# A change to a kernel

A Trainium2 kernel in raw Bass. Each change is traced through the code before it is run; then its result is given, and at the end why.

## The inputs

From the reference program:

~~~python
D_MODEL = 1024
BATCH = 1
SEQ = 256
DEPTH = 1
CHUNK = 64
RNN_WIDTH = 1024
RNN_BLOCKS = 16
RNN_BLOCK_DIM = RNN_WIDTH // RNN_BLOCKS
CONV_WIDTH = 4
LRU_C = 8.0
FOX_HEADS = 16
FOX_HEAD_DIM = 64
FOX_WIDTH = FOX_HEADS * FOX_HEAD_DIM
QUERY_BLOCK = 128
N_BRANCHES = 2
IN_COLS = 2 * RNN_WIDTH + 3 * FOX_WIDTH + FOX_HEADS + N_BRANCHES * D_MODEL
N_EXPERTS = 32
TOP_K = 4
D_FF = 1024
SWIGLU_LIMIT = 7.0
SWIGLU_ALPHA = 1.702
RMS_EPS = 1e-6
kernel_name = "hybrid_rglru_fox_moe_block"
_drawn_inputs = setup_inputs
def setup_inputs(seed: int = 0) -> dict:
    key = jax.random.key(seed)
    ks = jax.random.split(key, 24)
    f32 = jnp.float32
    nrm = lambda k, shape, scale: jax.random.normal(k, shape, f32) * scale
    u = jax.random.uniform(ks[9], (RNN_WIDTH,), f32, 0.9, 0.999)
    sig_l = u ** (1.0 / LRU_C)
    lru_lambda = jnp.log(sig_l) - jnp.log1p(-sig_l)
    return {
        "x": nrm(ks[0], (BATCH, SEQ, D_MODEL), 1.0),
        "g_mix": 1.0 + nrm(ks[1], (D_MODEL,), 0.02),
        "w_in": nrm(ks[2], (D_MODEL, IN_COLS), D_MODEL ** -0.5),
        "conv_w": nrm(ks[3], (CONV_WIDTH, RNN_WIDTH), CONV_WIDTH ** -0.5),
        "conv_b": nrm(ks[4], (RNN_WIDTH,), 0.01),
        "w_rg": nrm(ks[5], (RNN_BLOCKS, RNN_BLOCK_DIM, RNN_BLOCK_DIM), RNN_BLOCK_DIM ** -0.5),
        "b_rg": nrm(ks[6], (RNN_WIDTH,), 0.01),
        "w_ig": nrm(ks[7], (RNN_BLOCKS, RNN_BLOCK_DIM, RNN_BLOCK_DIM), RNN_BLOCK_DIM ** -0.5),
        "b_ig": nrm(ks[8], (RNN_WIDTH,), 0.01),
        "lru_lambda": lru_lambda,
        "b_f": 2.0 + nrm(ks[10], (FOX_HEADS,), 0.1),
        "w_lru_out": nrm(ks[11], (RNN_WIDTH, D_MODEL), RNN_WIDTH ** -0.5),
        "w_fox_out": nrm(ks[12], (FOX_WIDTH, D_MODEL), FOX_WIDTH ** -0.5),
        "w_o": nrm(ks[13], (D_MODEL, D_MODEL), D_MODEL ** -0.5),
        "g_ffn": 1.0 + nrm(ks[14], (D_MODEL,), 0.02),
        "w_router": nrm(ks[15], (D_MODEL, N_EXPERTS), D_MODEL ** -0.5),
        "b_router": nrm(ks[16], (N_EXPERTS,), 0.01),
        "w_gate_up": nrm(ks[17], (N_EXPERTS, D_MODEL, 2 * D_FF), D_MODEL ** -0.5),
        "b_gate_up": nrm(ks[18], (N_EXPERTS, 2 * D_FF), 0.01),
        "w_down": nrm(ks[19], (N_EXPERTS, D_FF, D_MODEL), D_FF ** -0.5),
        "b_down": nrm(ks[20], (N_EXPERTS, D_MODEL), 0.01),
        "g_final": 1.0 + nrm(ks[21], (D_MODEL,), 0.02),
    }
def setup_inputs(seed=0):
    import zlib
    import numpy as np
    out = dict(_drawn_inputs(seed))
    spreads = {}
    factors = {'b_rg': 26.616, 'b_ig': 25.74, 'b_gate_up': 8.0, 'b_down': 8.0, 'g_final': 20.972}
    for name, (base, spread) in spreads.items():
        noise = np.random.default_rng([zlib.crc32(name.encode()), seed]).standard_normal(out[name].shape)
        drawn = base * np.exp(spread * noise) if base else spread * noise
        out[name] = __import__('jax').numpy.asarray(drawn.astype(out[name].dtype))
    for name, factor in factors.items():
        out[name] = (out[name] * factor).astype(out[name].dtype)
    return out
~~~

## The kernel

This version passes the check below. Parts that the changes do not touch are left out, as marked.

~~~python
import math
from contextlib import ExitStack
import numpy as np
import concourse.bass as bass
from concourse import mybir
F32 = mybir.dt.float32
F32R = mybir.dt.float32r
I32 = mybir.dt.int32
ALU = mybir.AluOpType
ACT = mybir.ActivationFunctionType
AX = mybir.AxisListType
P = 128
S, D = 256, 1024
TT = S // P
KT = D // P
HEADS, HD = 16, 64
F_REST, F_ROWS = 96, 112
N_EXP, TOP_K, FF = 32, 4, 1024
CONV = 4
RMS_EPS = 1e-6
LRU_C = 8.0
LIMIT, ALPHA = 7.0, 1.702
MASKED = -1e30
BIG = 3.0e38
CC = 256
CHUNK = 2048
MIX_RING = 8
SLOTS = 64
ROUNDS = S // SLOTS
PAIRS = N_EXP // 2
GU_CHUNKS, DN_CHUNKS = KT, KT // 2
EXP_CHUNKS = GU_CHUNKS + DN_CHUNKS
ALL_CHUNKS = N_EXP * EXP_CHUNKS
C_LRU, C_K, C_Q, C_V, C_LG, C_GL, C_GF, C_WL, C_WF, C_WO = (4 * i for i in range(10))
MIX_CHUNKS = 40
W_IN_COL = {C_LRU: 0, C_K: 3072, C_Q: 2048, C_V: 4096, C_LG: 1024, C_GL: 5136, C_GF: 6160}
F_COL = 5120
assert MIX_CHUNKS % MIX_RING == 0
def together(e0):
    return [(e, c) for lo, hi in ((0, GU_CHUNKS), (GU_CHUNKS, EXP_CHUNKS)) for e in (e0, e0 + 1) for c in range(lo, hi)]
ORDER = together(0) + [(e, c) for e in range(2, N_EXP - 2) for c in range(EXP_CHUNKS)] + together(N_EXP - 2)
PLACE = {ec: q for q, ec in enumerate(ORDER)}
SCRATCH = 1024
N_PLACES = 23
PAIR_AT = [1, 3, 5, 7, 9, 21, 19, 11, 13, 15, 17]
SINGLES = 12
QUAD_AT = [7, 19, 11, 15, 1]
FIRST = [0] + [p + i for p in PAIR_AT for i in range(2)]
QUAD_FROM, QUAD_TO = EXP_CHUNKS * 8, EXP_CHUNKS * (N_EXP - 4)
def plan():
    loads = [(h, 1, FIRST[h % N_PLACES]) for h in range(N_PLACES + 1 + SINGLES)]
    for turn, h in enumerate(range(N_PLACES + 1 + SINGLES, QUAD_FROM, 2)):
        loads.append((h, 2, PAIR_AT[(turn + SINGLES // 2) % len(PAIR_AT)]))
    for turn, h in enumerate(range(QUAD_FROM, ALL_CHUNKS, 4)):
        p = QUAD_AT[turn % len(QUAD_AT)]
        loads += [(h, 4, p)] if h < QUAD_TO else [(h, 2, p), (h + 2, 2, p + 2)]
    h, _, p = loads.pop()
    return loads + [(h, 1, p), (h + 1, 1, p + 1)]
LOADS = plan()
BY_HALVES = range(N_PLACES - 4, N_PLACES)
AFTER, COUNT, LOAD_OF, PLACE_OF, TOTAL = [], [], {}, {}, [0] * N_PLACES
_last = {}
for _i, (_h, _n, _p) in enumerate(LOADS):
    AFTER.append(max((_last.get(_p + _m, -1) for _m in range(_n))))
    TOTAL[_p] += 2 if _i in BY_HALVES else 1
    COUNT.append(TOTAL[_p])
    for _m in range(_n):
        _last[_p + _m] = _h + _m
        LOAD_OF[_h + _m], PLACE_OF[_h + _m] = _i, _p + _m
EARLY = {20: 0, 24: 1, 32: 2, 36: 3}
NVEC = 72
V_GMIX, V_CONVW, V_CONVB, V_BRG, V_BIG, V_LAM, V_GFFN = 0, 8, 40, 48, 56, 64, 72
def hybrid_block(nc, x, g_mix, w_in, conv_w, conv_b, w_rg, b_rg, w_ig, b_ig, lru_lambda, b_f,
                 w_lru_out, w_fox_out, w_o, g_ffn, w_router, b_router, w_gate_up, b_gate_up,
                 w_down, b_down, g_final, out):
    ctx = ExitStack()
    with ctx:
        def sb(name, shape, dt=F32):
            return ctx.enter_context(nc.sbuf_tensor(name, shape, dt))
        def bank(name):
            return ctx.enter_context(nc.psum_tensor(name, [P, 512], F32))
        def sem(name):
            return ctx.enter_context(nc.semaphore(name))
        def alias(name, shape, dt, at):
            return nc.alloc_sbuf_tensor_at(name, shape, dt, offset=at)
        BUF = 4 * CHUNK
        PADDED = 4 * KT * (S + CONV - 1)
# ... lines 88 to 90 left out
        def take(n=BUF):
            at = where[0]
            where[0] += n
            return at
        def room(name, n):
            sb(name, [P, n // 4])
            return nc.sbuf_base - n
# ... lines 98 to 112 left out
        XC = alias("XC", [P, KT, S], F32, xc_at)
        r_at, i_at = at["r"], at["i"]
        R = alias("R", [P, KT, S], F32, r_at)
        I = alias("I", [P, KT, S], F32, i_at)
        y_hi = alias("y_hi", [P, KT, S], F32R, r_at)
        y_lo = alias("y_lo", [P, KT, S], F32R, i_at)
        LG = alias("LG", [P, KT, S], F32, lg_at)
        Q = alias("Q", [P, KT, S], F32, q_at)
        K = alias("K", [P, KT, S], F32, k_at)
        V = alias("V", [P, TT, D], F32, v_at)
        gl_at = take()
        GL = alias("GL", [P, KT, S], F32, gl_at)
        GF = alias("GF", [P, KT, S], F32, lp_at)
        probs_at = room("probs", 2 * 4 * 2 * 3 * P)
        L = alias("L", [P, 2, 3 * P], F32, probs_at)
        PT = alias("PT", [P, 2, 3 * P], F32, probs_at + 4 * 2 * 3 * P)
# ... lines 129 to 149 left out
        def flat(t):
            return t[:, :, :].rearrange("p a b -> p (a b)")
# ... lines 152 to 165 left out
        def as_read(t):
            return t.rearrange("q t (m i n) -> q t m i n", m=2, i=4)
# ... lines 168 to 170 left out
        slot = [alias(f"slot{i}", [P, CHUNK], F32, p) for i, p in enumerate(place_at)]
# ... lines 172 to 176 left out
        def strips(c):
            return as_read(x2)[:, :, c // 2, :, c % 2 * 64:c % 2 * 64 + 64]
        def h2T_at(k):
            return x_sb[:, k % 2, k // 2 * S:(k // 2 + 1) * S] if k < KT - 2 else h2T_tail[:, k % 2, :]
# ... lines 181 to 191 left out
        actT = gate.rearrange("p (j h s) -> p j h s", h=2, s=SLOTS)
        actT_late = alias("actT_late", [P, 512], F32, bias_at)[:, :].rearrange("p (j h s) -> p j h s", h=2, s=SLOTS)
        Y = flat(x_sb)[:, 1536:2048]
# ... lines 195 to 201 left out
        EW = N_EXP + TOP_K
# ... lines 203 to 211 left out
        acc_pair = [ctx.enter_context(nc.psum_tensor(n, [P, 1024], F32)) for n in ("s", "pt")]
        ps, (pt, po) = ([both[:, 0:512], both[:, 512:1024]] for both in acc_pair)
        ga, gb = bank("ga"), bank("gb")
# ... lines 215 to 221 left out
        loaded = [sem(f"slot{i}_loaded") for i in range(N_PLACES)]
# ... lines 223 to 229 left out
        chunk_done = sem("chunk_done")
# ... lines 231 to 247 left out
                             "pt_ready", "o_psum", "o_evac"))
        sumsq2, sumsq2_ready, rms2, bgu_part_ready, bgu_split, rest_row_ready, h2T_psum, h2T_ready, router_psum, neg_top, exp_top, mask_ready, pos_psum = (
            sem(n) for n in ("sumsq2", "sumsq2_ready", "rms2", "bgu_part_ready", "bgu_split", "rest_row_ready", "h2T_psum", "h2T_ready", "router_psum", "neg_top",
                             "exp_top", "mask_ready", "pos_psum"))
        comb_ready, maxp_ready, maxT_psum, flag_ready = (
            sem(n) for n in ("comb_ready", "maxp_ready", "maxT_psum", "flag_ready"))
        sel_first, gathered_early, first_by_act, first_by_dve = sem("sel_first"), sem("gathered_early"), sem("first_by_act"), sem("first_by_dve")
        sel_ready, selw_ready, onehot_ready, gathered, hga_ready, hgb_ready, gate_ready, up_ready, sig_ready, glu_ready, act_ready = (
            sem(n) for n in ("sel_ready", "selw_ready", "onehot_ready", "gathered", "hga_ready", "hgb_ready", "gate_ready",
                             "up_ready", "sig_ready", "glu_ready", "act_ready"))
        selw_transposed, selwt_ready, act_transposed, actT_ready, y_ready, scattered = (
            sem(n) for n in ("selw_transposed", "selwt_ready", "act_transposed", "actT_ready", "y_ready",
                             "scattered"))
        moe_round = sem("moe_round")
        bdn_split, table_sets, h2T_last, marked = sem("bdn_split"), sem("table_sets"), sem("h2T_last"), sem("marked")
        sumsq3, rms3, final_ready, out_stored = (sem(n) for n in ("sumsq3", "rms3", "final_ready", "out_stored"))
        block = ctx.enter_context(nc.Block())
        def mixer_chunk_src(c):
            g = c // 4 * 4
            if g == C_V:
                pair, half = divmod(c - g, 2)
                col = W_IN_COL[g] + pair * 2 * CC
                return w_in[half * D // 2:(half + 1) * D // 2, col:col + 2 * CC].rearrange("(k p) n -> p k n", p=P)
            if g in W_IN_COL:
                w, col = w_in, W_IN_COL[g] + (c - g) * CC
            else:
                w, col = {C_WL: w_lru_out, C_WF: w_fox_out, C_WO: w_o}[g], (c - g) * CC
            return w[:, col:col + CC].rearrange("(k p) n -> p k n", p=P)
        @block.sync
        def _(sp):
            for t in range(TT):
                sp.dma_start(x_sb[:, t, :], x[0, t * P:(t + 1) * P, :]).then_inc(x_loaded[t], 16)
            def load_src(e, c, n):
                if c < GU_CHUNKS:
                    rows, i0 = w_gate_up[bass.ds(e, 1), c // 4 * 4 * P:(c // 4 + 1) * 4 * P, :], c % 4
                else:
                    j, i0 = divmod(c - GU_CHUNKS, 2)
                    rows = w_down[bass.ds(e, 1), 4 * j * P:4 * (j + 1) * P, :]
                return rows.rearrange("e (p i) n -> p (e i n)", i=4)[:, i0 * CHUNK:(i0 + n) * CHUNK]
            def mix_split(c):
                sp.wait_ge(lo_front_ready, c + 1)
                sp.wait_ge(lo_back_ready, c + 1)
            free_after = {mix_at[i]: (lambda c=MIX_CHUNKS - MIX_RING + i: mix_split(c)) for i in range(MIX_RING)}
            free_after[at["spare"]] = free_after[at["spare2"]] = lambda: None
            free_after[lg_at] = lambda: sp.wait_ge(ylru_ready, 1)
            free_after[k_at] = lambda: sp.wait_ge(s_psum, HEADS)
            free_after[v_at] = lambda: sp.wait_ge(o_psum, HEADS)
            free_after[q_at] = lambda: (sp.wait_ge(o_hi_ready, 2), sp.wait_ge(o_lo_ready, 2))
            free_after[hl_at] = lambda: sp.wait_ge(chunk_done, C_WF + 4)
            free_after[lp_at] = lambda: sp.wait_ge(merged_ready, 5)
            free_after[xc_at] = lambda: (sp.wait_ge(m_hi_ready, 5), sp.wait_ge(m_lo_ready, 5))
            free_after[whi_at[0]] = free_after[wlo_at[0]] = lambda: sp.wait_ge(chunk_done, MIX_CHUNKS - 1)
            def load_expert(load):
                h, n, p = LOADS[load]
                e, c = ORDER[h]
                if AFTER[load] < 0:
                    free_after[place_at[p]]()
                else:
                    sp.wait_ge(chunk_done, MIX_CHUNKS + AFTER[load] + 1)
                to = {1: slot, 2: pairs, 4: quads}[n][p]
                if n < 4 or c < GU_CHUNKS:
                    sp.dma_start(to[:, :], load_src(e, c, n)).then_inc(loaded[p], 16)
                else:
                    sp.dma_start(to[:, :].rearrange("p (m x) -> p m x", m=2),
                                 w_down[bass.ds(e, 1), :, :].rearrange("e (m p i) n -> p (e m) (i n)", m=2, p=P)).then_inc(loaded[p], 16)
            for c in range(MIX_CHUNKS):
                if c == 4:
# ... lines 315 to 332 left out
                        for h in range(2):
                            sp.dma_start(bd[HD * h:HD * h + HD, :, HD * h:HD * h + HD], heads[h]).then_inc(gatew_loaded, 16)
            load_expert(len(EARLY))
            for i in range(4):
                sp.dma_start(bgu_raw[i * N_EXP:(i + 1) * N_EXP, :].rearrange("e (q n) -> e q n", q=2),
                             b_gate_up.rearrange("e (q h n) -> h e q n", q=2, h=2)[i // 2]).then_inc(late_loaded, 16)
            for i in range(4):
                sp.dma_start(bdn_raw[i * N_EXP:(i + 1) * N_EXP, :], b_down[:, i // 2 * 512:(i // 2 + 1) * 512]).then_inc(late_loaded, 16)
            for load in range(len(EARLY) + 1, BY_HALVES[0]):
                load_expert(load)
            for part in range(2):
                if part == 0:
                    sp.wait_ge(half_chunk, 3)
                else:
                    sp.wait_ge(chunk_done, MIX_CHUNKS)
                for load in BY_HALVES:
                    h, _, p = LOADS[load]
                    cols = slice(part * CHUNK // 2, (part + 1) * CHUNK // 2)
                    sp.dma_start(slot[p][:, cols], load_src(*ORDER[h], 1)[:, cols]).then_inc(loaded[p], 16)
            for load in range(N_PLACES, len(LOADS)):
                load_expert(load)
            sp.wait_ge(chunk_done, MIX_CHUNKS + N_PLACES + 1)
            sp.dma_start(gfin_b, g_final.rearrange("(a n) -> a n", a=1).broadcast_to([P, D])).then_inc(gfin_loaded, 16)
            sp.wait_ge(flag_ready, 1)
            over = sp.value_load(flag_i[0:1, 0:1], min_val=0, max_val=1)
            with sp.If(over > 0):
                sp.wait_ge(chunk_done, MIX_CHUNKS + ALL_CHUNKS)
                with sp.Fori(1, ROUNDS) as r:
                    with sp.Fori(0, N_EXP) as e:
                        for c in range(EXP_CHUNKS):
                            sp.wait_ge(chunk_done, r * ALL_CHUNKS + e * EXP_CHUNKS + (MIX_CHUNKS + c - EXP_CHUNKS + 1))
                            sp.dma_start(slot[spill + c][:, :], load_src(e, c, 1)).then_inc(loaded[spill + c], 16)
            sp.end_ifs()
            for t in range(TT):
                for h in range(2):
                    sp.wait_ge(final_ready, 2 * t + h + 1)
                    sp.dma_start(out[0, t * P:(t + 1) * P, h * 512:(h + 1) * 512],
                                 yo[:, t, h * 512:(h + 1) * 512]).then_inc(out_stored, 16)
            sp.wait_ge(out_stored, 16 * TT * 2)
        @block.gpsimd
        def _(g):
            steps = [0]
            def link(ins):
                steps[0] += 1
                ins.then_inc(gp_step, 1)
                g.wait_ge(gp_step, steps[0])
# ... lines 379 to 418 left out
        def _(act):
            steps = [0]
            def link(ins):
                steps[0] += 1
                ins.then_inc(act_step, 1)
                act.wait_ge(act_step, steps[0])
# ... lines 425 to 435 left out
            def evac(c):
                g, j = c // 4 * 4, c % 4
                act.wait_ge(chunk_done, c + 1)
                src = pj[c % 2][:, :].rearrange("p (a s) -> p a s", a=2)
                if g == C_V:
# ... lines 441 to 449 left out
            def split(c):
                act.wait_ge(mix_loaded[c % MIX_RING], 16 * (c // MIX_RING + 1))
                if c >= 2:
                    act.wait_ge(chunk_done, c - 1)
                act.activation(w_hi[c % 2][:, :, :], mix[c % MIX_RING].rearrange("p (k n) -> p k n", k=KT),
                               ACT.Identity).then_inc(hi_ready, 1)
            def after_chunk(c):
                if c + 2 < MIX_CHUNKS:
                    split(c + 2)
                if c < C_WL:
                    evac(c)
            def first_tap(c):
                act.wait_ge(pad_ready, 1)
                act.wait_ge(act_evac, c + 1)
                for j in (2 * c, 2 * c + 1):
                    act.activation(XC[:, j, :], lru_pad[:, j, 0:S], ACT.Identity, scale=vec[:, V_CONVW + j:V_CONVW + j + 1],
                                   bias=vec[:, V_CONVB + j:V_CONVB + j + 1]).then_inc(tap_ready, 1)
# ... lines 467 to 475 left out
            split(2)
            act.wait_ge(chunk_done, 1)
            act.activation(lru_pad[:, 0, CONV - 1:], pj[0][:, 0:S], ACT.Identity)
            act.activation(lru_pad[:, 1, CONV - 1:], gb[:, 0:S], ACT.Identity).then_inc(act_evac, 1)
            act.wait_ge(hT_lo_ready, 4)
            for j in range(KT):
# ... lines 482 to 547 left out
            for j in range(3):
                after_chunk(C_WF + j)
                act.wait_ge(chunk_done, C_WF + j + 1)
                act.wait_ge(merged_ready, j + 1)
                act.activation(y_hi[:, 2 * j:2 * j + 2, :], mg[:, 2 * j:2 * j + 2, :], ACT.Identity).then_inc(m_hi_ready, 1)
# ... lines 553 to 597 left out
            def hg_copy(p):
                act.wait_ge(gathered, p * 2 + 1)
                for k in range(KT // 2):
                    ins = act.activation(hg[:, k, :, :], ga[:, k * P:(k + 1) * P].rearrange("p (i s) -> p i s", i=2), ACT.Identity,
                                         scale=gain[:, k // 4, k % 4:k % 4 + 1])
                ins.then_inc(hga_ready, 1)
            def sigmoid_of(n):
                act.wait_ge(gate_ready, n + 1)
                act.activation(sig, gate, ACT.Sigmoid, scale=ALPHA).then_inc(sig_ready, 1)
            def actT_copy(n, to=actT, src=pj[0]):
                act.wait_ge(act_transposed, n + 1)
                act.activation(to, src[:, :].rearrange("p (j h s) -> p j h s", h=2, s=SLOTS), ACT.Identity).then_inc(actT_ready, 1)
            def selWT_copy(p, src=pj[1]):
                act.wait_ge(selw_transposed, p + 1)
                act.activation(selWT, src[:, :].rearrange("p (i n) -> p i n", i=2), ACT.Identity).then_inc(selwt_ready, 1)
            def Y_copy(n, chunks=None):
                act.wait_ge(chunk_done, n * EXP_CHUNKS + (MIX_CHUNKS + EXP_CHUNKS) if chunks is None else chunks)
                act.activation(Y, gb[:, :], ACT.Identity).then_inc(y_ready, 1)
            def first_copy(j, ready):
                for k in (2 * j, 2 * j + 1):
                    ins = act.activation(hg[:, k, :, :], quarter_bank[j][:, k % 2 * P:(k % 2 + 1) * P].rearrange("p (i s) -> p i s", i=2),
                                         ACT.Identity, scale=gain[:, k // 4, k % 4:k % 4 + 1])
                    ins.then_inc(ready, 1)
# ... lines 621 to 647 left out
            actT_copy(N_EXP - 1)
            act.wait_ge(chunk_done, MIX_CHUNKS + ALL_CHUNKS - DN_CHUNKS)
            act.activation(Y, gb[:, :], ACT.Identity).then_inc(y_ready, 1)
            act.wait_ge(flag_ready, 1)
            over = act.value_load(flag_i[0:1, 0:1], min_val=0, max_val=1)
# ... lines 653 to 666 left out
            act.end_ifs()
            act.activation(stat[:, 60:61], epsc[:, 0:1], ACT.Sqrt).then_inc(rms3, 1)
            act.wait_ge(gfin_loaded, 16)
            for t in range(TT):
                act.wait_ge(scattered, TT * N_EXP - 1 + t)
                act.activation(junk[t], acc_pair[t][:, :], ACT.Square, accum_out=stat[:, 62 + t:63 + t]).then_inc(sumsq3, 1)
                act.wait_ge(sumsq3, t + 1)
                act.activation(stat[:, 64 + t:65 + t], stat[:, 62 + t:63 + t], ACT.Sqrt, scale=1.0 / D,
                               bias=epsc[:, 0:1]).then_inc(rms3, 1)
        @block.vector
        def _(dve):
            v = nc.vector
            steps = [0]
            def link(ins):
                steps[0] += 1
                ins.then_inc(dve_step, 1)
                dve.wait_ge(dve_step, steps[0])
# ... lines 684 to 694 left out
            for t in range(TT):
                v.tensor_scalar(xs[:, t, :], x_sb[:, t, :], stat[:, 4 + t:5 + t], None, ALU.mult).then_inc(xs_ready, 1)
            v.memset(lru_pad[:, :, 0:CONV - 1], 0.0).then_inc(pad_ready, 1)
            dve.wait_ge(vec_psum, 1)
# ... lines 699 to 701 left out
            def split_lower(c):
                dve.wait_ge(hi_ready, c + 1)
                src = mix[c % MIX_RING].rearrange("p (k n) -> p k n", k=KT)
                for half, ready in ((slice(0, KT // 2), lo_front_ready), (slice(KT // 2, KT), lo_back_ready)):
                    v.tensor_tensor(w_lo[c % 2][:, half, :], src[:, half, :], w_hi[c % 2][:, half, :].bitcast(F32),
                                    ALU.subtract).then_inc(ready, 1)
# ... lines 708 to 733 left out
            def half_log1p_start(e, y, w, q):
                link(v.tensor_scalar(w, e, 2.0, None, ALU.add))
                link(v.reciprocal(w, w))
                link(v.tensor_tensor(y, e, w, ALU.mult))
                link(v.tensor_tensor(w, y, y, ALU.mult))
                link(v.tensor_scalar(q, w, 1.0 / 15.0, None, ALU.mult))
            def half_log1p_end(y, w, q):
                for k in (13, 11, 9, 7, 5, 3):
                    link(v.scalar_tensor_tensor(q, q, 1.0 / k, w, ALU.add, ALU.mult))
                link(v.scalar_tensor_tensor(q, q, 1.0, y, ALU.add, ALU.mult))
            def decay(j):
                dve.wait_ge(ri_ready, 2 * j + 1)
                v.tensor_scalar(R[:, j, :], R[:, j, :], lam[:, 0, j:j + 1], None, ALU.mult).then_inc(loga_ready, 1)
# ... lines 747 to 791 left out
            def merge_lru(c):
                dve.wait_ge(gl_ready, 1)
                dve.wait_ge(chunk_done, C_WL + c + 1)
                v.tensor_tensor(mg[:, 2 * c:2 * c + 2, :], pj[c % 2][:, :].rearrange("p (a s) -> p a s", a=2),
                                GL[:, 2 * c:2 * c + 2, :], ALU.mult).then_inc(dve_evac, 1)
# ... lines 797 to 882 left out
            def build_onehot(p):
                v.tensor_tensor(onehot[:, :, :], pick[:, bass.ds(p * 2, 2)].unsqueeze(2).broadcast_to([P, 2, P]),
                                same_half[:, :].unsqueeze(1).broadcast_to([P, 2, P]), ALU.mult).then_inc(onehot_ready, 1)
# ... lines 886 to 894 left out
            def add_last(t):
                v.tensor_tensor(strips(3)[:, t, :, :].rearrange("q i n -> q n i"),
                                x_sb[:, t, 3 * CC:].rearrange("q (n i) -> q n i", i=4),
                                pj[1 - t][:, t * CC:(t + 1) * CC].rearrange("q (n i) -> q n i", i=4), ALU.add).then_inc(x2_last, 1)
            def copy_h2T(t):
                dve.wait_ge(h2T_psum, 4 + 2 * t)
                cols = slice(t * P, (t + 1) * P)
                v.tensor_copy(h2T_tail[:, :, cols], acc[1][1][:, :].rearrange("p (a b) -> p a b", a=2)[:, :, cols]).then_inc(h2T_last, 1)
            def sum_squares(t):
                dve.wait_ge(sumsq2, TT * 3 + t + 1)
                v.tensor_reduce(stat[:, 20 + t:21 + t], stat[:, 48 + 4 * t:52 + 4 * t], AX.X, ALU.add).then_inc(sumsq2_ready, 1)
            def rms_inverse(t):
                dve.wait_ge(rms2, t + 1)
                link(v.reciprocal(stat[:, 26 + t:27 + t], stat[:, 22 + t:23 + t]))
            def logits(t):
                dve.wait_ge(router_psum, t + 1)
                link(v.scalar_tensor_tensor(lg[:, t, TOP_K:], (ga, gb)[t][:, 0:N_EXP], stat[:, 26 + t:27 + t],
                                            brt[:, :], ALU.mult, ALU.add))
                link(v.max(top8[:, t, :], lg[:, t, :]))
            def mask(t):
                link(v.match_replace(rep[:, t, :], top8[:, t, :], lg[:, t, :], -BIG))
                v.tensor_tensor(msk[:, t, :], rep[:, t, TOP_K:], lg[:, t, TOP_K:], ALU.not_equal).then_inc(mask_ready, 1)
            def negate_top(t):
                v.tensor_scalar(stat[:, 30 + t:31 + t], top8[:, t, TOP_K:TOP_K + 1], -1.0, None, ALU.mult).then_inc(neg_top, 1)
            def positions(t):
                dve.wait_ge(mask_ready, t + 1)
                dve.wait_ge(pos_psum, t + 1)
                link(v.scalar_tensor_tensor(pos[:, t, :], pos_at[t], 1.0, msk[:, t, :], ALU.add, ALU.mult))
# ... lines 923 to 938 left out
            def combine_weights():
                dve.wait_ge(exp_top, TT)
                link(v.tensor_tensor(expw[:, :, :], expw[:, :, :], msk[:, :, :], ALU.mult))
                link(v.reduce_sum(stat[:, 32:34], expw[:, :, :], AX.X))
                link(v.reciprocal(stat[:, 34:36], stat[:, 32:34]))
                v.tensor_tensor(comb, expw[:, :, :], stat[:, 34:36].unsqueeze(2).broadcast_to([P, TT, N_EXP]), ALU.mult).then_inc(comb_ready, 1)
                dve.wait_ge(comb_ready, 1)
            def find_overflow():
                dve.wait_ge(maxT_psum, 1)
                link(v.reduce_max(flag[0:1, 0:1], po[0:1, 0:P], AX.X))
                link(v.tensor_scalar(flag[0:1, 1:2], flag[0:1, 0:1], float(SLOTS) + 0.5, None, ALU.is_gt))
                v.tensor_copy(flag_i[0:1, 0:1], flag[0:1, 1:2]).then_inc(flag_ready, 1)
            def select(p, t):
                for i in range(2):
                    e = 2 * p + i
                    ins = v.tensor_scalar(sel[:, t, i, :], iota[:, 0, :], pos[:, t, e:e + 1], stat[:, 26 + t:27 + t], ALU.is_equal,
                                          ALU.mult)
                return ins
            def build_sel(p):
                select(p, 0)
                select(p, 1).then_inc(sel_ready, 1)
            def weigh_sel(p):
                for t in range(TT):
                    for i in range(2):
                        e = 2 * p + i
                        ins = v.tensor_scalar(selW[:, t, i, :].rearrange("p (u s) -> p u s", u=2), iota[:, :, :], pos[:, t, e:e + 1],
                                              comb[:, t, e:e + 1], ALU.is_equal, ALU.mult)
                ins.then_inc(selw_ready, 1)
            def build_sel_at(p, marks):
                v.tensor_tensor(sel, iota[:, :, :].unsqueeze(1).broadcast_to([P, TT, 2, SLOTS]),
                                pos[:, :, bass.ds(p * 2, 2)].unsqueeze(3).broadcast_to([P, TT, 2, SLOTS]),
                                ALU.is_equal).then_inc(marked, 1)
                dve.wait_ge(marked, marks + 1)
                v.tensor_tensor(sel.rearrange("p t i s -> p t (i s)"), sel.rearrange("p t i s -> p t (i s)"),
                                stat[:, 26:28].unsqueeze(2).broadcast_to([P, TT, P]), ALU.mult).then_inc(sel_ready, 1)
            def weigh_sel_at(p, marks):
                wide = [P, 2, 2, SLOTS]
                halves = [selW[:, t, :, :].rearrange("p i (u s) -> p i u s", u=2) for t in range(TT)]
                for t in range(TT):
                    v.tensor_tensor(halves[t], iota[:, :, :].unsqueeze(1).broadcast_to(wide),
                                    pos[:, t, bass.ds(p * 2, 2)].unsqueeze(2).unsqueeze(3).broadcast_to(wide),
                                    ALU.is_equal).then_inc(marked, 1)
                dve.wait_ge(marked, marks + 3)
                for t in range(TT):
                    ins = v.tensor_tensor(halves[t], halves[t],
                                          comb[:, t, bass.ds(p * 2, 2)].unsqueeze(2).unsqueeze(3).broadcast_to(wide), ALU.mult)
                ins.then_inc(selw_ready, 1)
            def hg_copy(p):
                dve.wait_ge(gathered, p * 2 + 2)
                v.tensor_tensor(hg[:, KT // 2:, :, :].rearrange("p i e s -> p i (e s)"),
                                gb[:, :].rearrange("p (i n) -> p i n", i=4),
                                gain[:, 1, :].unsqueeze(2).broadcast_to([P, KT // 2, P]), ALU.mult).then_inc(hgb_ready, 1)
            def glu_of(n, chunks=None):
                dve.wait_ge(chunk_done, n * EXP_CHUNKS + (MIX_CHUNKS + GU_CHUNKS) if chunks is None else chunks)
                v.tensor_scalar(gate, pj[0][:, :], LIMIT, None, ALU.min).then_inc(gate_ready, 1)
                v.tensor_scalar(up, pj[1][:, :], LIMIT, -LIMIT, ALU.min, ALU.max).then_inc(up_ready, 1)
                dve.wait_ge(gate_ready, n + 1)
                dve.wait_ge(sig_ready, n + 1)
                v.tensor_tensor(gate, gate, sig, ALU.mult).then_inc(glu_ready, 1)
                dve.wait_ge(up_ready, n + 1)
                dve.wait_ge(glu_ready, n + 1)
                v.scalar_tensor_tensor(up, up, 1.0, gate, ALU.add, ALU.mult).then_inc(act_ready, 1)
# ... lines 1001 to 1008 left out
            def first_copy(j, ready):
                v.tensor_tensor(hg[:, 2 * j:2 * j + 2, :, :].rearrange("p k i s -> p k (i s)"),
                                quarter_bank[j][:, 0:2 * P].rearrange("p (k n) -> p k n", k=2),
                                gain[:, j // 2, j % 2 * 2:j % 2 * 2 + 2].unsqueeze(2).broadcast_to([P, 2, P]), ALU.mult).then_inc(ready, 1)
# ... lines 1013 to 1019 left out
            for n in range(N_EXP):
# ... lines 1021 to 1024 left out
                if n % 2 and p < PAIRS:
# ... lines 1026 to 1029 left out
                    weigh_sel(p)
                    dve.wait_ge(chunk_done, n * EXP_CHUNKS + (MIX_CHUNKS + GU_CHUNKS + 1))
                    build_onehot(p)
                if n == N_EXP - 1:
                    dve.wait_ge(chunk_done, MIX_CHUNKS + ALL_CHUNKS)
                    v.tensor_copy(Y_last, ga[:, :]).then_inc(y_ready, 1)
                    dve.wait_ge(flag_ready, 1)
                    over = dve.value_load(flag_i[0:1, 0:1], min_val=0, max_val=1)
            with dve.If(over > 0):
                with dve.Fori(1, ROUNDS) as r:
# ... lines 1040 to 1042 left out
                    with dve.Fori(0, PAIRS) as p:
                        pair, n = r * PAIRS + p, r * N_EXP + p * 2
                        dve.wait_ge(moe_round, r)
                        build_sel_at(p, pair * 3 - 3 * PAIRS)
                        dve.wait_ge(chunk_done, n * EXP_CHUNKS + MIX_CHUNKS)
                        build_onehot(p)
                        dve.wait_ge(selw_transposed, pair)
# ... lines 1050 to 1056 left out
            for t in range(TT):
                dve.wait_ge(rms3, t + 2)
                link(v.reciprocal(stat[:, 44 + t:45 + t], stat[:, 64 + t:65 + t]))
                for h in range(2):
                    v.scalar_tensor_tensor(yo[:, t, h * 512:(h + 1) * 512], acc[t][h][:, :], stat[:, 44 + t:45 + t],
                                           gfin_b[:, h * 512:(h + 1) * 512], ALU.mult, ALU.mult).then_inc(final_ready, 1)
        @block.tensor
        def _(pe):
            mm = nc.tensor.matmul
            pe.wait_ge(ident_ready, 1)
            def stay_awake(count, to=pj[1]):
                for _ in range(count):
                    mm(to[:, 0:P], ident[:, :], ident[:, :], start=True, stop=True)
            stay_awake(18)
            pe.wait_ge(rows_loaded, 112)
            for i in range(4):
                nc.tensor.transpose(ga[:, NVEC + 2 * i:NVEC + 2 * i + 2], g2[:, :].rearrange("m (n i) -> m i n", i=4)[:, i, :], ident[0:2, 0:2])
            nc.tensor.transpose(ga[:, 0:NVEC], rows[0:NVEC, :], ident[0:NVEC, 0:NVEC]).then_inc(vec_psum, 1)
            for j in range(KT):
                for t in range(TT):
# ... lines 1077 to 1084 left out
            def free_pj(c):
                if c - 2 >= C_WL:
                    pe.wait_ge(dve_evac, c - 1 - C_WL)
                elif c >= 2:
                    pe.wait_ge(act_evac, {C_V + 1: C_V, C_V + 2: C_V, C_V + 3: C_V, C_V + 4: C_V + 2}.get(c, c - 1))
            def v_chunk(c):
# ... lines 1091 to 1099 left out
                for t in range(TT):
                    for m in range(KT // 2):
# ... lines 1102 to 1104 left out
                        for n, (w, x_) in enumerate(((w_hi, hT_hi), (w_hi, hT_lo), (w_lo, hT_hi))):
                            last = mm(v_banks[pair][t][:, :], x_[:, k, t * P:(t + 1) * P],
                                      w[b][:, 2 * m:2 * m + 2, :].rearrange("p a n -> p (a n)"),
                                      start=(k == 0 and n == 0), stop=(k == KT - 1 and n == 2))
                last.then_inc(chunk_done, 1)
            def chunk(c):
                g = c // 4 * 4
# ... lines 1112 to 1119 left out
                for a, k in order:
# ... lines 1121 to 1135 left out
                    if c == C_WF + 3 and (a, k) == (0, KT - 1):
                        last.then_inc(half_chunk, 1)
                last.then_inc(chunk_done, 1)
            def first_chunk():
                pe.wait_ge(hi_ready, 1)
                for n, (w, x_) in enumerate(((w_hi, hT_hi), (w_lo, hT_hi), (w_hi, hT_lo))):
                    for a in range(2):
                        for k in range(KT):
# ... lines 1144 to 1151 left out
                            last = mm((pj[0], gb)[a][:, 0:S], w[0][:, k, a * P:(a + 1) * P], x_[:, k, :],
                                      start=(n == 0 and k == 0), stop=(n == 2 and k == KT - 1))
                last.then_inc(chunk_done, 1)
            first_chunk()
            for c in range(1, C_K):
# ... lines 1157 to 1164 left out
            def sum_f_parts():
                pe.wait_ge(f_parts_ready, 1)
                pe.wait_ge(pick_ready, 1)
                for r0 in range(0, P, 2 * HEADS):
                    last = mm(po[r0:r0 + 2 * HEADS, 0:S], pick[:, 0:2 * HEADS], f_parts, start=True, stop=True)
                last.then_inc(f_psum, 1)
# ... lines 1171 to 1232 left out
            def x2_transpose(c, tiles=range(TT)):
                pe.wait_ge(dve_evac, C_WO - C_WL + c // 2 + 2)
                if c >= 2:
                    pe.wait_ge(x2_last, tiles[0] + 1)
                for j in range(2):
                    for t in tiles:
                        last = nc.tensor.transpose(acc[c // 2][c % 2][:, j * S + t * P:j * S + (t + 1) * P],
                                                   x2[:, t, (2 * c + j) * P:(2 * c + j + 1) * P], ident[:, :])
                last.then_inc(h2T_psum, 1)
            def route(c, t):
                for k in (2 * c, 2 * c + 1):
                    last = mm((ga, gb)[t][:, 0:N_EXP], h2T_at(k)[:, t * P:(t + 1) * P], wr[:, k, :], start=(k == 0),
                              stop=(k == KT - 1))
                return last
            def last_chunk():
                b = (MIX_CHUNKS - 1) % 2
                pe.wait_ge(lo_front_ready, MIX_CHUNKS)
                free_pj(MIX_CHUNKS - 1)
                for t in range(TT):
                    for k in range(KT):
                        if t == 0 and k == KT // 2:
                            pe.wait_ge(lo_back_ready, MIX_CHUNKS)
                        if t == 0 and k == KT - 2:
                            pe.wait_ge(h2T_ready, 2)
# ... lines 1257 to 1269 left out
                        if k == (KT - 1, KT // 2 - 1)[t]:
                            last.then_inc(half_chunk, 1)
                last.then_inc(chunk_done, 1)
            for c in range(3):
                chunk(C_WO + c)
# ... lines 1275 to 1298 left out
            def transpose_max():
                pe.wait_ge(maxp_ready, 1)
                nc.tensor.transpose(po[0:1, 0:P], stat[:, 36:37], ident[:, :]).then_inc(maxT_psum, 1)
            def add_residual(t, h):
                mm(acc[t][h][:, :], ident[:, :], as_read(x2)[:, t, h, :, :].rearrange("q i n -> q n i"), start=False, stop=True,
                   skip_group_check=True)
            def gather_half(b):
                for k in range(b * KT // 2, (b + 1) * KT // 2):
                    for t in range(TT):
                        last = mm((ga, gb)[b][:, k % 4 * P:(k % 4 + 1) * P], x2[:, t, k * P:(k + 1) * P], sel[:, t, :, :],
                                  start=(t == 0), stop=(t == TT - 1))
                last.then_inc(gathered, 1)
            def gate_up_bias(i, start=True):
                for b in range(2):
                    mm(pj[b][:, :], onehot[:, i, :], bgu[:, b * 512:(b + 1) * 512], start=start, stop=False, skip_group_check=not start)
            def gate_up(i, chunk_at, pair=None, between=None):
                if pair != 0:
                    gate_up_bias(i)
                for c in range(GU_CHUNKS):
                    w = chunk_at(c)
                    if between:
                        between(c)
                    if pair == 0 and c == 3:
                        gather_quarter(2)
                        gather_quarter(3)
                    if pair == 0 and c % 4 < 2:
                        pe.wait_ge(first_by_act, c // 2 + c % 2 + 1)
                    elif pair == 0 and c % 2 == 0:
                        pe.wait_ge(first_by_dve, c // 4 + 1)
                    if pair == 0 and c == 2:
                        pe.wait_ge(bgu_split, 1)
                        pe.wait_ge(onehot_ready, 1)
                        gate_up_bias(0, start=False)
                    if c == KT // 2 and pair:
                        pe.wait_ge(hgb_ready, pair)
                    for q in range(4):
                        h = SLOTS * (q % 2)
                        last = mm(pj[q // 2][h:h + SLOTS, :], hg[:, c, i, :], w[:, q * 512:(q + 1) * 512],
                                  start=(pair == 0 and c == 0), stop=(c == GU_CHUNKS - 1), skip_group_check=(pair == 0))
                    last.then_inc(chunk_done, 1)
            def transpose_selW(to=pj[1]):
                for i in range(2):
                    for t in range(TT):
                        last = nc.tensor.transpose(to[:, (i * TT + t) * P:(i * TT + t + 1) * P], selW[:, t, i, :], ident[:, :])
                last.then_inc(selw_transposed, 1)
            def transpose_act(to=pj[0]):
                for j in range(4):
                    last = nc.tensor.transpose(to[:, j * P:(j + 1) * P],
                                               up.rearrange("p (r i) -> p i r", i=4)[:, j, :], ident[:, :])
                last.then_inc(act_transposed, 1)
            def down_bias(i, to=gb):
                mm(to[:, :], onehot[:, i, :], bdn[:, :], start=True, stop=False)
            def down(i, chunk_at, actT=actT, to=gb, which=range(DN_CHUNKS)):
                for c in which:
                    w = chunk_at(GU_CHUNKS + c)
                    for a in range(2):
                        f = 2 * c + a
                        for q in range(2):
                            h = SLOTS * q
                            last = mm(to[h:h + SLOTS, :], actT[:, f % 4, f // 4, :],
                                      w[:, a * D + q * 512:a * D + (q + 1) * 512], start=False, stop=(f == KT - 1))
                    last.then_inc(chunk_done, 1)
            def scatter(i, t, first=False, Y=Y):
                for q in range(2):
                    h = SLOTS * q
                    last = mm(acc[t][q][:, :], selWT[h:h + SLOTS, i, t * P:(t + 1) * P], Y[h:h + SLOTS, :],
                              start=first, stop=True, skip_group_check=True)
                last.then_inc(scattered, 1)
            def gather_tile(t):
                for j in range(2):
                    for k in (2 * j, 2 * j + 1):
                        last = mm(quarter_bank[j][:, k % 2 * P:(k % 2 + 1) * P], x2[:, t, k * P:(k + 1) * P], sel[:, t, :, :],
                                  start=(t == 0 and k % 2 == 0), stop=(t == TT - 1), skip_group_check=True)
                    if t == TT - 1:
                        last.then_inc(gathered_early, 1)
            def gather_quarter(j):
                for k in (2 * j, 2 * j + 1):
                    for t in range(TT):
                        last = mm(quarter_bank[j][:, k % 2 * P:(k % 2 + 1) * P], x2[:, t, k * P:(k + 1) * P], sel[:, t, :, :],
                                  start=(t == 0), stop=(t == TT - 1))
                last.then_inc(gathered, 1)
            pe.wait_ge(sel_first, 1)
            gather_tile(0)
            pe.wait_ge(sel_ready, 1)
            gather_tile(1)
            def chunk_of(n, c):
                h = PLACE[n, c]
                load = LOAD_OF[h]
                if h == LOADS[load][0]:
                    pe.wait_ge(loaded[PLACE_OF[h]], 16 * COUNT[load])
                first, n_halves, p = LOADS[load]
                return {1: slot, 2: pairs, 4: quads}[n_halves][p][:, bass.ts(h - first, CHUNK)]
            def early_transposes(c):
                if c == 2:
                    pe.wait_ge(act_ready, 1)
                    transpose_act(pt)
                if c == 4:
                    pe.wait_ge(flag_ready, 1)
                    pe.wait_ge(selw_ready, 1)
                    transpose_selW(po)
            gate_up(0, lambda c: chunk_of(0, c), 0)
            pe.wait_ge(sel_ready, 2)
            gather_half(0)
            transpose_max()
            pe.wait_ge(gate_ready, 1)
            pe.wait_ge(up_ready, 1)
            gate_up(1, lambda c: chunk_of(1, c), between=early_transposes)
            pe.wait_ge(bdn_split, 1)
            pe.wait_ge(actT_ready, 1)
            down_bias(0)
            down(0, lambda c: chunk_of(0, c), actT_first)
# ... lines 1410 to 1414 left out
            for t in range(TT):
                scatter(0, t, True)
            pe.wait_ge(actT_ready, 2)
            pe.wait_ge(hgb_ready, 1)
            down_bias(1)
            down(1, lambda c: chunk_of(1, c))
            for n in range(2, N_EXP - 1):
                p, i = divmod(n, 2)
                def chunk_at(c):
                    return chunk_of(n, c)
                if i == 0:
# ... lines 1426 to 1442 left out
                pe.wait_ge(act_ready, n + 1)
                transpose_act()
                scatter(1 - i, 1)
                if n == N_EXP - 2:
                    break
                pe.wait_ge(actT_ready, n + 1)
                if i == 1 and p + 1 < PAIRS:
                    pe.wait_ge(hgb_ready, p + 1)
                down_bias(i)
                down(i, chunk_at)
                if 20 <= n < 20 + 2 * TT:
                    add_residual((n - 20) // 2, n % 2)
            pe.wait_ge(actT_ready, N_EXP - 1)
            pe.wait_ge(selwt_ready, PAIRS)
            gate_up(1, lambda c: chunk_of(N_EXP - 1, c))
            down_bias(0)
            down(0, lambda c: chunk_of(N_EXP - 2, c), actT_late, which=range(0, 2))
            pe.wait_ge(act_ready, N_EXP)
            transpose_act()
            down(0, lambda c: chunk_of(N_EXP - 2, c), actT_late, which=range(2, 4))
            down_bias(1, ga)
            pe.wait_ge(y_ready, N_EXP - 1)
            scatter(0, 0)
            pe.wait_ge(actT_ready, N_EXP)
            down(1, lambda c: chunk_of(N_EXP - 1, c), to=ga)
            scatter(0, 1)
            over = pe.value_load(flag_i[0:1, 0:1], min_val=0, max_val=1)
            pe.wait_ge(y_ready, N_EXP)
            for t in range(TT):
                scatter(1, t, Y=Y_last)
            with pe.If(over > 0):
                with pe.Fori(1, ROUNDS) as r:
                    with pe.Fori(0, PAIRS) as p:
                        pair = r * PAIRS + p
                        pe.wait_ge(sel_ready, pair + 1)
                        gather_half(0)
                        gather_half(1)
                        pe.wait_ge(hga_ready, pair)
                        pe.wait_ge(hgb_ready, pair)
                        pe.wait_ge(onehot_ready, pair + 1)
                        for i in range(2):
                            n = r * N_EXP + p * 2 + i
                            def chunk_at(c):
                                pe.wait_ge(loaded[spill + c], n * 16 + 16 * (TOTAL[spill + c] - N_EXP + 1))
                                return slot[spill + c][:, :]
                            gate_up(i, chunk_at)
# ... lines 1489 to 1492 left out
                            transpose_act()
                            pe.wait_ge(actT_ready, n + 1)
                            pe.wait_ge(selwt_ready, pair + 1)
                            down_bias(i)
# ... lines 1497 to 1501 left out
_INS = ["x", "g_mix", "w_in", "conv_w", "conv_b", "w_rg", "b_rg", "w_ig", "b_ig", "lru_lambda", "b_f", "w_lru_out",
        "w_fox_out", "w_o", "g_ffn", "w_router", "b_router", "w_gate_up", "b_gate_up", "w_down", "b_down", "g_final"]
def kernel(**inputs):
# ... lines 1505 to 1508 left out
    for name in _INS:
        a = np.ascontiguousarray(inputs[name])
        arrays[f"in_{name}"] = a
        args.append(nc.dram_tensor(f"in_{name}", a.shape, mybir.dt.from_np(a.dtype), kind="ExternalInput").ap())
    out = nc.dram_tensor("out_0", inputs["x"].shape, F32, kind="ExternalOutput").ap()
# ... lines 1514 to 1517 left out
~~~

## The check

Each version is built for the chip and then run in the instruction-level simulator with its race detector on. The run must end, and the outputs must be finite and agree with the reference within bounds. A version can fail by a data race, a semaphore race, a deadlock, NaN or inf, wrong values, a read of memory that it has not written, or a refusal by the build. The simulator fills memory that was never written with NaN and refuses most reads of bytes that still belong to an earlier tile.

## Change 1, to the kernel above

~~~diff
--- before.py
+++ after.py
@@ -53,11 +53,15 @@
         loads.append((h, 2, PAIR_AT[(turn + SINGLES // 2) % len(PAIR_AT)]))
     for turn, h in enumerate(range(QUAD_FROM, ALL_CHUNKS, 4)):
         p = QUAD_AT[turn % len(QUAD_AT)]
-        loads += [(h, 4, p)] if h < QUAD_TO else [(h, 2, p), (h + 2, 2, p + 2)]
-    h, _, p = loads.pop()
-    return loads + [(h, 1, p), (h + 1, 1, p + 1)]
+        if h < QUAD_TO:
+            loads.append((h, 4, p))
+        elif h < ALL_CHUNKS - 2 * DN_CHUNKS:
+            loads += [(h, 2, p), (h + 2, 2, p + 2)]
+        else:
+            loads += [(h + m, 1, p + m) for m in range(4)]
+    return loads
 LOADS = plan()
-BY_HALVES = range(N_PLACES - 4, N_PLACES)
+BY_HALVES = (*range(N_PLACES - 4, N_PLACES), len(LOADS) - 1)
 AFTER, COUNT, LOAD_OF, PLACE_OF, TOTAL = [], [], {}, {}, [0] * N_PLACES
 _last = {}
 for _i, (_h, _n, _p) in enumerate(LOADS):
@@ -345,12 +349,17 @@
                     sp.wait_ge(half_chunk, 3)
                 else:
                     sp.wait_ge(chunk_done, MIX_CHUNKS)
-                for load in BY_HALVES:
+                for load in BY_HALVES[:-1]:
                     h, _, p = LOADS[load]
                     cols = slice(part * CHUNK // 2, (part + 1) * CHUNK // 2)
                     sp.dma_start(slot[p][:, cols], load_src(*ORDER[h], 1)[:, cols]).then_inc(loaded[p], 16)
-            for load in range(N_PLACES, len(LOADS)):
+            for load in range(N_PLACES, BY_HALVES[-1]):
                 load_expert(load)
+            h, _, p = LOADS[BY_HALVES[-1]]
+            sp.wait_ge(chunk_done, MIX_CHUNKS + AFTER[BY_HALVES[-1]] + 1)
+            for part in range(2):
+                cols = slice(part * CHUNK // 2, (part + 1) * CHUNK // 2)
+                sp.dma_start(slot[p][:, cols], load_src(*ORDER[h], 1)[:, cols]).then_inc(loaded[p], 16)
             sp.wait_ge(chunk_done, MIX_CHUNKS + N_PLACES + 1)
             sp.dma_start(gfin_b, g_final.rearrange("(a n) -> a n", a=1).broadcast_to([P, D])).then_inc(gfin_loaded, 16)
             sp.wait_ge(flag_ready, 1)
@@ -1348,11 +1357,13 @@
                 last.then_inc(act_transposed, 1)
             def down_bias(i, to=gb):
                 mm(to[:, :], onehot[:, i, :], bdn[:, :], start=True, stop=False)
-            def down(i, chunk_at, actT=actT, to=gb, which=range(DN_CHUNKS)):
+            def down(i, chunk_at, actT=actT, to=gb, which=range(DN_CHUNKS), second_half=None):
                 for c in which:
                     w = chunk_at(GU_CHUNKS + c)
                     for a in range(2):
                         f = 2 * c + a
+                        if second_half and f == KT - 1:
+                            second_half()
                         for q in range(2):
                             h = SLOTS * q
                             last = mm(to[h:h + SLOTS, :], actT[:, f % 4, f // 4, :],
@@ -1385,7 +1396,7 @@
                 h = PLACE[n, c]
                 load = LOAD_OF[h]
                 if h == LOADS[load][0]:
-                    pe.wait_ge(loaded[PLACE_OF[h]], 16 * COUNT[load])
+                    pe.wait_ge(loaded[PLACE_OF[h]], 16 * (COUNT[load] - (load == BY_HALVES[-1])))
                 first, n_halves, p = LOADS[load]
                 return {1: slot, 2: pairs, 4: quads}[n_halves][p][:, bass.ts(h - first, CHUNK)]
             def early_transposes(c):
@@ -1455,16 +1466,19 @@
             pe.wait_ge(actT_ready, N_EXP - 1)
             pe.wait_ge(selwt_ready, PAIRS)
             gate_up(1, lambda c: chunk_of(N_EXP - 1, c))
+            def last_half():
+                pe.wait_ge(loaded[PLACE_OF[ALL_CHUNKS - 1]], 16 * COUNT[BY_HALVES[-1]])
             down_bias(0)
+            down_bias(1, ga)
             down(0, lambda c: chunk_of(N_EXP - 2, c), actT_late, which=range(0, 2))
             pe.wait_ge(act_ready, N_EXP)
             transpose_act()
             down(0, lambda c: chunk_of(N_EXP - 2, c), actT_late, which=range(2, 4))
-            down_bias(1, ga)
+            pe.wait_ge(actT_ready, N_EXP)
+            down(1, lambda c: chunk_of(N_EXP - 1, c), to=ga, which=range(0, 1))
             pe.wait_ge(y_ready, N_EXP - 1)
             scatter(0, 0)
-            pe.wait_ge(actT_ready, N_EXP)
-            down(1, lambda c: chunk_of(N_EXP - 1, c), to=ga)
+            down(1, lambda c: chunk_of(N_EXP - 1, c), to=ga, which=range(1, DN_CHUNKS), second_half=last_half)
             scatter(0, 1)
             over = pe.value_load(flag_i[0:1, 0:1], min_val=0, max_val=1)
             pe.wait_ge(y_ready, N_EXP)
~~~

### Trace

1. Hunks in order.
   - `plan()`: the tail from h = 376 becomes eight single loads, and the final pop-and-split goes.
   - `BY_HALVES`: becomes a tuple with the last load index appended, so `COUNT` and `TOTAL` of that load's place rise by 2.
   - SP queue: the old half loop uses `BY_HALVES[:-1]`. The general loop stops before the last load, which is issued as two 1024-column DMAs, both adding to `loaded[p]`.
   - `down`: gains the hook `second_half`, called at f = 7.
   - `chunk_of`: the last load's wait drops by 16.
   - PE tail: `last_half` is added, `down_bias(1, ga)` moves up, the `actT_ready` wait moves up, and the last `down` is split around `scatter(0, 0)`.

2. Plan arithmetic. ALL_CHUNKS = 384, QUAD_FROM = 96, QUAD_TO = 336. Turn 60 is h = 336 at place 7. The tail turns are 360 at 19, 364 at 11, 368 at 15, 372 at 1, 376 at 7 and 380 at 19. The new limit is 384 - 8 = 376, so 336 to 375 stay pairs. Loads 376..379 go to places 7..10 and 380..383 to 19..22. All indices are below 23, and `slot` has an entry for each place. The final load is (383, 1, 22).

3. Are the tail places free when refilled? Places 7..10 last held 356..359, and 19..22 last held 360..363. AFTER[load of 376] = 356 and AFTER[last] = 363. The new SP wait is `chunk_done >= 40 + 363 + 1 = 404`. Chunk 363 is expert 30, chunk 3, consumed in `gate_up` of expert 30 before any down chunk. No cycle arises, and the old bytes have been read; `chunk_done` still rises in ORDER.

4. Sources of the singles. For c = 8..11, `divmod(c - 8, 2)` gives (0,0), (0,1), (1,0), (1,1). Each takes 2048 of the 4096 columns of a (i n) row. A pair read the same columns two chunks at a time, so values and layout agree. `chunk_of` waits at each load head with h - first = 0 and returns `slot[p][:, 0:2048]`.

5. Counts of place 22. `FIRST[12]` = 22, so loads h = 12 and h = 35 count there: 2. Pairs count at head 21 and quads at head 19. The old halves, loads 19..22, go to places 15..18. The last load adds 2, so COUNT = TOTAL[22] = 4. Before the last load `loaded[22]` stands at 32. The first-half wait is 16 * 3 = 48, and `last_half` waits for 64. The overflow branch uses TOTAL, and for n = 32 its wait is 16 * (TOTAL + 1).

6. Which bytes does each half feed? For c = 3, a = 0 reads `w[:, 0:1024]`, the first DMA's columns. For a = 1, f = 7 reads 1024:2048, and `second_half()` runs before its first matmul. On columns alone the split is right.

7. Moved bias: does `down_bias(1, ga)` overwrite a live bank? The last earlier use of `ga` shown is the pair-15 gather, read by `hg_copy` on the scalar engine. Expert 31's `gate_up` consumes `hg`, and the bias follows it on the queue; no printed instruction between the new and old positions reads or writes `ga`. The wait in the pair prologue is in omitted lines, but between the two positions PE gains only `act_ready`, a matter of `up` and the pj banks. `onehot` for pair 15 is already required by `down_bias(0)`. Nothing new is exposed by the move.

8. Moved `actT_ready >= 32`: can it lock? `transpose_act()` precedes it on PE. The scalar queue prints `actT_copy(N_EXP - 1)` before the wait for `chunk_done >= 40 + 384 - 4 = 420`, so the copy needs nothing from `y_ready`. Expert 31's first down chunk then raises `chunk_done` to 421, which still meets that wait, and it writes `ga` while the Y copy reads `gb`. The banks differ. The copy writes `actT`, while expert 30's down reads `actT_late`. The DVE `Y_last` copy waits for 424, after every write of `ga`. This part closes.

9. The `loaded[22]` waits again: can 48 be met by anything but the first half? SP issues, without a wait between them:
   `sp.dma_start(slot[p][:, cols], ...).then_inc(loaded[p], 16)` for part 0, then for part 1. The last SP wait is 404, before both. From 32, the first half adds 16 and the second adds 16, and both are in flight together. Each spans 128 partitions, so each runs on 16 SDMA engines and posts 16 separate +1 writes. The Trainium skill's DMA page says that when two DMAs in flight share a semaphore, the lower threshold can be met by a mixture of their engine increments, and that completion is not FIFO per issuing engine. For example, 10 from part 0 plus 6 from part 1 gives 32 + 16 = 48 with six engines' shares of part 0 still missing.

10. Does another line close that? Before reading `slot[22]` for a = 0, PE has only the wait for 48 in `chunk_of`. The wait for 64 comes at f = 7, after the f = 6 matmuls have read columns 0:1024. No `chunk_done` wait or other semaphore orders part 0's landing before those reads. The two DMAs sharing the SP queue does not order their completion either.

11. Did the earlier halves have the same form? Loads 19..22 also place two DMAs on one semaphore, but `chunk_of` waits for the full COUNT, which only both complete DMAs reach. Successive whole loads of one place are separated by a `chunk_done` wait that follows consumption. The printed uses `x_loaded[t]` (one semaphore per tile) and `out_stored` (full total) never stop at an intermediate value with two transfers outstanding. The wait for 48 is therefore new in kind.

12. Remaining points. The hook defaults to None, so other `down` calls are unchanged. `which=range(0, 1)` and `range(1, 4)` together cover four chunks, and stop falls at f = 7. `ga` keeps accumulating across `scatter(0, 0)`, which writes an `acc` bank. `gfin_b`'s load and `flag_ready` still follow the last load on SP.

13. Weighing. Plan, places, sources, banks and moved waits close. What stays open is the wait for 48 on `loaded[22]`, which increments of either half-load can meet and which is the only guard of the first half. It exists on every schedule, since both DMAs are issued back to back. The consequent data hazard follows from it, so the ambiguous wait ranks first. The forecast is a semaphore race; the remaining doubt is whether the detector treats two DMAs of one queue as ordered.

Verdict before the run: it fails with a semaphore race (chance of passing: 22 in 100).

### Result

The version failed with a semaphore race.

~~~text
SemaphoreRace: PE (I-7921) waits for semaphore $130 slot22_loaded >= 48, which can be met by SP (I-579) (incremented it to 48) and also by SP (I-580) (incremented it to 64): on hardware the wait may pass after either.
~~~

## Trying a fix

Step 9 found this fault. PE's `slot22_loaded >= 48` needs part 0 (I-579), but part 1 (I-580) can supply its increments. The halves need separate semaphores. `out_stored`, idle until the final stores, carries part 1; no other printed wait stops midway, and no semaphore is added.

~~~diff
--- before.py
+++ after.py
@@ -67,5 +67,5 @@
 for _i, (_h, _n, _p) in enumerate(LOADS):
     AFTER.append(max((_last.get(_p + _m, -1) for _m in range(_n))))
-    TOTAL[_p] += 2 if _i in BY_HALVES else 1
+    TOTAL[_p] += 2 if _i in BY_HALVES[:-1] else 1
     COUNT.append(TOTAL[_p])
     for _m in range(_n):
@@ -360,5 +360,5 @@
             for part in range(2):
                 cols = slice(part * CHUNK // 2, (part + 1) * CHUNK // 2)
-                sp.dma_start(slot[p][:, cols], load_src(*ORDER[h], 1)[:, cols]).then_inc(loaded[p], 16)
+                sp.dma_start(slot[p][:, cols], load_src(*ORDER[h], 1)[:, cols]).then_inc((loaded[p], out_stored)[part], 16)
             sp.wait_ge(chunk_done, MIX_CHUNKS + N_PLACES + 1)
             sp.dma_start(gfin_b, g_final.rearrange("(a n) -> a n", a=1).broadcast_to([P, D])).then_inc(gfin_loaded, 16)
@@ -378,5 +378,5 @@
                     sp.dma_start(out[0, t * P:(t + 1) * P, h * 512:(h + 1) * 512],
                                  yo[:, t, h * 512:(h + 1) * 512]).then_inc(out_stored, 16)
-            sp.wait_ge(out_stored, 16 * TT * 2)
+            sp.wait_ge(out_stored, 16 * (TT * 2 + 1))
         @block.gpsimd
         def _(g):
@@ -1397,5 +1397,5 @@
                 load = LOAD_OF[h]
                 if h == LOADS[load][0]:
-                    pe.wait_ge(loaded[PLACE_OF[h]], 16 * (COUNT[load] - (load == BY_HALVES[-1])))
+                    pe.wait_ge(loaded[PLACE_OF[h]], 16 * COUNT[load])
                 first, n_halves, p = LOADS[load]
                 return {1: slot, 2: pairs, 4: quads}[n_halves][p][:, bass.ts(h - first, CHUNK)]
@@ -1468,5 +1468,5 @@
             gate_up(1, lambda c: chunk_of(N_EXP - 1, c))
             def last_half():
-                pe.wait_ge(loaded[PLACE_OF[ALL_CHUNKS - 1]], 16 * COUNT[BY_HALVES[-1]])
+                pe.wait_ge(out_stored, 16)
             down_bias(0)
             down_bias(1, ga)
~~~

`loaded[22]` now reaches 48 only through part 0, and `TOTAL[22]` becomes 3. `out_stored` reaches 16 through part 1; the output stores follow PE's wait through `scattered`, `rms3` and `final_ready`, and SP ends at 80. The risks are a use of `out_stored` in left-out lines and a fault of the moved tail that the first message hid. Both look small. Chance of passing: 86 in 100.

The patched version passed the check.

The run confirms that the message is gone and that the moved tail passes in the simulator; the patched version was not run on a chip. The patch cures the fault and keeps both half-loads in flight and the split consumption, giving up only `out_stored` as a pure store count. That `out_stored` is idle earlier rests on left-out lines. No hunk was tested alone, and the result does not show that the overflow branch ran.

## Why change 1 failed

A wait that is the guard of one transfer must not be satisfiable by the increments of another one in flight on the same semaphore. The message shows that rule, and the Trainium skill's DMA page gives the mechanism, as step 9 says. By that page a chip could read stale columns and give wrong values (not run). Before the change one whole load on the semaphore protected this read. The kept halves of loads 19 to 22 share semaphores too, but PE waits there for both.

The trace in hindsight. The forecast before the run of change 1 was right, by the real cause; steps 9 and 10 decided it. Step 7 has one false phrase: "PE gains only `act_ready`". Between the two places of `down_bias(1, ga)`, `chunk_of` also makes PE wait on `loaded` for the single loads 376 to 379, places 7 to 10; its conclusion stands. Step 7 also leaned on the left-out pair prologue. The result settles step 13's doubt about two DMAs of one queue: for this wait the checker does not take their increments of one semaphore as ordered. The patched version keeps the moved bias, the moved `actT_ready` wait and the tail of single loads, so those closings hold in the simulator.

To carry over. When one load is split into two DMAs so that a consumer can start on the first part, check whether its wait stops at an intermediate value of a semaphore that both DMAs increment while in flight; the shared SP queue does not order their completion.
